# A change to a kernel

A Trainium2 kernel in raw Bass. Each change is traced through the code before it is run; then its result is given, and at the end why.

## The inputs

From the reference program:

~~~python
D_MODEL = 1024
BATCH = 1
SEQ = 256
DEPTH = 2
N_A_LAYERS = DEPTH // 2
N_B_LAYERS = DEPTH - N_A_LAYERS
HEAD_DIM = 64
N_HEADS_A = D_MODEL // HEAD_DIM
WIDTH_A = N_HEADS_A * HEAD_DIM
DECAY_LORA = 64
ICLR_LORA = 64
N_HEADS_B = D_MODEL // HEAD_DIM
WIDTH_B = N_HEADS_B * HEAD_DIM
MOBA_BLOCK = 256
MOBA_TOPK = 3
QUERY_CHUNK = 16
ROPE_THETA = 500000.0
ROPE_DIM = HEAD_DIM // 4
RMS_EPS = 1e-6
GN_EPS = 64e-5
NEG = -1e30
DEPTH_2 = 1
N_META = 16
EPS = 1e-6
BLOCK = 128
D_RNN = D_MODEL
RG_BLOCKS = 8
RG_BS = D_RNN // RG_BLOCKS
CONV_W = 4
RG_C = 8.0
MLA_HEADS = 16
Q_LORA = 384
KV_LORA = 256
QK_NOPE = 64
QK_ROPE = 32
V_DIM = 64
ROPE_BASE = 10000.0
PEER_HEADS = 8
PEER_NKEYS = 128
PEER_EXPERTS = PEER_NKEYS * PEER_NKEYS
PEER_QDIM = 256
PEER_TOPK = 16
IN_SIZES = (D_RNN, D_RNN, Q_LORA, KV_LORA, QK_ROPE, D_MODEL, D_MODEL)
IN_SPLITS = tuple(int(s) for s in np.cumsum(IN_SIZES)[:-1])
D_IN = int(sum(IN_SIZES))
_drawn_inputs = setup_inputs
def setup_inputs(seed=0):
    out = dict(first_inputs(seed))
    for name, value in second_inputs(seed + 1).items():
        if name != "x":
            out[name + "_2"] = value
    return out
def setup_inputs(seed=0):
    import zlib
    import numpy as np
    out = dict(_drawn_inputs(seed))
    spreads = {}
    factors = {'gn_w_a': 3.192,
     'gn_b_a': 3.029,
     'norm_kv': 5.745,
     'k_norm': 6.43,
     'norm_b': 5.958,
     'q_norm_b': 8.0,
     'norm1_g_2': 15.472,
     'rg_ba_2': 64.0,
     'rg_bx_2': 64.0,
     'q_norm_g_2': 34.015,
     'kv_norm_g_2': 41.901,
     'norm2_g_2': 121.979,
     'final_g_2': 183.979,
     'conv_b_2': 8.0}
    for name, (base, spread) in spreads.items():
        noise = np.random.default_rng([zlib.crc32(name.encode()), seed]).standard_normal(out[name].shape)
        drawn = base * np.exp(spread * noise) if base else spread * noise
        out[name] = jnp.asarray(drawn.astype(out[name].dtype))
    for name, factor in factors.items():
        out[name] = (out[name] * factor).astype(out[name].dtype)
    return out
~~~

## The kernel

This version passes the check below. Parts that the changes do not touch are left out, as marked.

~~~python
from contextlib import ExitStack
import numpy as np
import concourse.bass as bass
from concourse import mybir
F32 = mybir.dt.float32
U32 = mybir.dt.uint32
ALU = mybir.AluOpType
ACT = mybir.ActivationFunctionType
AX = mybir.AxisListType
P = 128
D = 1024
KT = D // P
# ... lines 13 to 15 left out
TT = T // P
H = 16
HD = 64
# ... lines 19 to 62 left out
CONST_WIDTHS = [
    ("ident", P), ("ones", P), ("iota", TOPK), ("rope_m", S), ("rope_w", S), ("mask_m", 2 * S), ("meta", 8),
    ("headones", P), ("rotate", P), ("cum_in", P), ("tri", 3 * P), ("ident_c", HD),
    ("level", 6 * HD), ("level_t", 6 * HD), ("cos_b", T), ("sin_b", T), ("mask_b", 2 * T),
# ... lines 67 to 85 left out
def constants():
# ... lines 87 to 103 left out
    strict, incl = i[:, None] < i[None, :], i[:, None] <= i[None, :]
    put("tri", np.concatenate([incl, strict, incl], 1))
# ... lines 106 to 108 left out
    lev = []
    for n in range(6):
        s = 1 << n
        lev.append(((i[:, None] // (2 * s)) == (i[None, :] // (2 * s))) & (i[:, None] // s % 2 == 1) & (i[None, :] // s % 2 == 0))
    put("level", np.concatenate([folded(m) for m in lev], 1))
    put("level_t", np.concatenate([folded(m.T) for m in lev], 1))
# ... lines 115 to 136 left out
def pack_weights(w):
# ... lines 138 to 144 left out
    def tiles(m):
        return m.reshape(-1, P, m.shape[1]).transpose(1, 0, 2).reshape(P, -1)
# ... lines 147 to 167 left out
    for key, width in weight_slots() + first_queries():
# ... lines 169 to 181 left out
        out.append(np.ascontiguousarray(m).reshape(-1))
    return np.concatenate(out)
class Signal:
    def __init__(self, handle):
        self.handle, self.count = handle, 0
    def up(self):
        self.count += 1
        return self.handle, 1
    def dma(self):
        self.count += 16
        return self.handle, 16
class Core:
    def __init__(self, nc, ctx):
# ... lines 195 to 199 left out
        self.banks = [ctx.enter_context(nc.psum_tensor(f"bank{i}", [P, 512], F32)) for i in range(8)]
# ... lines 201 to 211 left out
    def sem(self, name):
        return self.ctx.enter_context(self.nc.semaphore(name))
    def counted(self, name):
        return Signal(self.sem(name))
    def sbuf(self, name, width):
        return self.ctx.enter_context(self.nc.sbuf_tensor(name, [P, width], F32))
    def claim(self, pe, key, b=None):
        if b is None:
            b = self.next_bank
            self.next_bank = (b + 1) % 8
        n = self.bank_full[b].count
        if n:
            pe.wait_ge(self.bank_free[b].handle, n)
        self.bank_at[key] = (b, n + 1)
        self.bank_full[b].count += 1
        return self.banks[b]
    def full(self, key):
        return self.bank_full[self.bank_at[key][0]].handle, 1
    def filled(self, eng, key):
        b, n = self.bank_at[key]
        eng.wait_ge(self.bank_full[b].handle, n)
        return self.banks[b]
    def free(self, key):
        return self.bank_free[self.bank_at[key][0]].handle, 1
    def copied(self, eng, key):
        b, n = self.bank_at[key]
        eng.wait_ge(self.bank_free[b].handle, n)
# ... lines 239 to 245 left out
    def used_now(self, key):
        handle, one = self.weights_used.up()
        self.slot_freed[self.slot_no[key]] = (handle, self.weights_used.count)
# ... lines 249 to 259 left out
    def link(self, eng, name, ins):
        chain = self.chain[name]
        ins.then_inc(*chain.up())
        eng.wait_ge(chain.handle, chain.count)
def tiles(ap, width):
    return ap.rearrange("p (n w) -> p n w", w=width)
def head_bcast(ap, n=H, width=HD):
    return ap.unsqueeze(2).to_broadcast([P, n, width])
# ... lines 268 to 277 left out
def time_mix(nc, core, g, block):
    claim, full, filled, free, copied, link = core.claim, core.full, core.filled, core.free, core.copied, core.link
    cst, vec, rows, small = cst_of(g), vec_of(g), g.rows, g.small
# ... lines 281 to 288 left out
    ar = core.arena[:, 3 * 2048:5 * 2048].rearrange("p (j a t) -> p j a t", j=KT, a=2)
    kT, bT = tiles(unit[5], T), tiles(unit[15], T)
    turned = {"a": ar[:, :, 0, :], "r": ar[:, :, 1, :], "k": kT, "b": bT, "y": kT}
    LA, LB = [tiles(unit[10], P), tiles(unit[13], P)], tiles(core.arena[:, 0:3 * 2048], 3 * P)
    X, TB = tiles(unit[8][:, 0:D], HD), tiles(unit[12][:, D:2 * D], HD)
    XT = [tiles(unit[8][:, D:2 * D], HD), tiles(unit[12][:, 0:D], HD)]
# ... lines 295 to 302 left out
    def span(b):
        return slice(b * HD, (b + 1) * HD)
    def cols(h):
        return slice(h * HD, (h + 1) * HD)
# ... lines 307 to 313 left out
    upto, less_own, before, carry_kept, carry_loaded = (sig(n) for n in ("upto", "less_own", "before", "carry_kept", "carry_loaded"))
    identity_set, started, zeroed, state_ready = sig("identity"), sig("started"), sig("zeroed"), sig("state")
    upper_done, u_up, u_top = (sig(n) for n in ("upper", "u_up", "u_top"))
    upper_at = {}
# ... lines 318 to 320 left out
    def _(pe):
        pe.wait_ge(g.ones_loaded.handle, 16)
        bank = claim(pe, ("ss_a", 0))
        pe.wait_ge(tree_sum.handle, 1)
        nc.tensor.matmul(bank[:, 0:P], cst("ones"), squares[:, 0, 0:P], start=True, stop=True).then_inc(*full(("ss_a", 0)))
        bank = claim(pe, ("ss_a", 1))
# ... lines 327 to 347 left out
        def project(n, name):
            pe.wait_ge(mixed.handle, 4 * KT + n)
            for half in range(2):
                banks = [claim(pe, (name, t, half)) for t in range(TT)]
                for kp in range(KT // 2):
                    key = (name, half, kp)
                    slot = core.weights(pe, key)
                    for t in range(TT):
                        for i in range(2):
                            k = 2 * kp + i
                            mm = nc.tensor.matmul(banks[t][:, :], mix[name][:, k, t * P:(t + 1) * P],
                                                  slot[:, i * 512:(i + 1) * 512], start=k == 0, stop=k == KT - 1)
                        if kp == KT // 2 - 1:
                            mm.then_inc(*full((name, t, half)))
                    if kp < KT // 2 - 1:
                        mm.then_inc(*core.used_now(key))
                    else:
                        core.used_by(key, (name, TT - 1, half))
        for t in range(TT):
            project_keys(t)
        slot = core.weights(pe, "lora")
        low = [claim(pe, ("lora", name))[n * LORA:(n + 1) * LORA, 0:T] for n, name in enumerate(("w", "a"))]
        for k in range(KT):
            for n, name in enumerate(("w", "a")):
                pe.wait_ge(mixed.handle, 2 * KT + 2 * k + n + 1)
                w = slot[:, (n * KT + k) * LORA:(n * KT + k + 1) * LORA]
                mm = nc.tensor.matmul(low[n], w, mix[name][:, k, :], start=k == 0, stop=k == KT - 1)
                if k == KT - 1:
                    mm.then_inc(*full(("lora", name)))
        core.used_by("lora", ("lora", "a"))
        pe.wait_ge(g.lora_loaded.handle, 16)
        pe.wait_ge(ones_set.handle, 1)
        for n, name in enumerate(("w", "a")):
            copied(pe, ("lora", name))
            for t in range(TT):
                for half in range(2):
                    key = ("z", name, t, half)
                    bank = claim(pe, key)
                    w2 = lora2[0:LORA + 1, n * D + half * 512:n * D + (half + 1) * 512]
                    nc.tensor.matmul(bank[:, :], tw[name][0:LORA + 1, t * P:(t + 1) * P], w2,
                                     start=True, stop=True).then_inc(*full(key))
        for n, name in ((1, "v"), (2, "r")):
            project(n, name)
        pe.wait_ge(g.cst_loaded.handle, 16)
        for t in range(TT):
            for half in range(2):
                key = ("cum_in", t, half)
                bank = claim(pe, key)
                nc.tensor.matmul(bank[:, :], cst("cum_in"), tok(SIG, t)[:, half * 512:(half + 1) * 512],
                                 start=True, stop=True).then_inc(*full(key))
        def gate_rows(half, parts):
            for kp in parts:
                if kp == 0:
                    for t in range(TT):
                        claim(pe, ("g", t, half))
                slot = core.weights(pe, ("g", half, kp))
                for t in range(TT):
                    bank = core.banks[core.bank_at["g", t, half][0]]
                    for i in range(2):
                        k = 2 * kp + i
                        mm = nc.tensor.matmul(bank[:, :], mix["g"][:, k, t * P:(t + 1) * P], slot[:, i * 512:(i + 1) * 512],
                                              start=k == 0, stop=k == KT - 1)
                    if kp == KT // 2 - 1:
                        mm.then_inc(*full(("g", t, half)))
                if kp < KT // 2 - 1:
                    mm.then_inc(*core.used_now(("g", half, kp)))
                else:
                    core.used_by(("g", half, kp), ("g", TT - 1, half))
        def pass_gate():
            while core.next_bank in [core.bank_at["g", t, 1][0] for t in range(TT)]:
                core.next_bank = (core.next_bank + 1) % 8
        def turn_rows(t):
            for n, (name, src) in enumerate(zip(turn_names, (KK, R, K, A))):
                pe.wait_ge(scaled.handle, 4 * t + n + 1)
                for quad in range(2):
                    key = ("turn", name, t, quad)
                    pass_gate()
                    bank = claim(pe, key)
                    for i in range(4):
                        j = 4 * quad + i
                        mm = nc.tensor.transpose(bank[:, i * P:(i + 1) * P], tok(src, t)[:, j * P:(j + 1) * P], cst("ident"))
                    mm.then_inc(*full(key))
        pe.wait_ge(mixed.handle, 4 * KT + 3)
        gate_rows(0, range(4))
        gate_rows(1, range(1))
        turn_rows(0)
        gate_rows(1, range(1, 2))
        turn_rows(1)
        gate_rows(1, range(2, 3))
        for quad in range(2):
            copied(pe, ("turn", "b", TT - 1, quad))
# ... lines 439 to 449 stand in the diff
                        mm = nc.tensor.matmul(banks[p][:, i * P:(i + 1) * P], bT[q:q + HD, j, at], ar[q:q + HD, j, 0, at],
# ... lines 451 to 456 stand in the diff
                    pass_gate()
                banks.append(claim(pe, ("lab", c, p)))
            for j in range(KT):
                for b in range(2):
# ... lines 461 to 467 stand in the diff
        def others(c, pair):
            at = slice(c * P, (c + 1) * P)
            banks = [claim(pe, ("lb", c, 2 * pair + p)) for p in range(2)]
            for p in range(2):
                q = p * HD
                nc.tensor.matmul(banks[p][:, 0:P], bT[q:q + HD, pair, at], ar[q:q + HD, pair, 1, at], start=True, stop=True)
            for p in range(2):
# ... lines 475 to 480 stand in the diff
                for b in range(2):
                    mm = nc.tensor.matmul(bank[span(b), cols(j)], lhs(2 * j + p, b), rhs(2 * j + p, b), start=True, stop=True)
                    if j == KT - 1:
                        mm.then_inc(*(full(key) if b else upper_done.up()))
            upper_at[key] = upper_done.count
# ... lines 486 to 502 stand in the diff
                    others(c, 2 * lev - 2)
                    if (c, lev) == (0, 1):
                        pass_gate()
                    others(c, 2 * lev - 1)
                    if (c, lev) == (0, 1):
# ... lines 508 to 519 stand in the diff
            def by_state(bank, which, half, stop):
                for i in range(4):
                    j = 4 * half + i
                    mm = nc.tensor.matmul(bank[:, i * P:(i + 1) * P], ar[:, j, which, at], state[:, j, :], start=False,
                                          stop=stop and i == 3)
                return mm
            heads = [range(8 * half, 8 * half + 8) for half in range(2)]
            for h in range(H - 4, H):
                copied(pe, ("lb", c, h))
            if c == 1:
                pe.wait_ge(state_ready.handle, 2)
            rhs, y, u = {}, {}, {}
            for half in range(2):
                rhs[half] = claim(pe, ("rhs", c, half))
                for i, h in enumerate(heads[half]):
                    mm = nc.tensor.matmul(rhs[half][:, cols(i)], LB[:, h, P:2 * P], tok(V, c)[:, cols(h)], start=i == 0,
                                          stop=c == 0 and i == 7)
                if c == 1:
                    mm = by_state(rhs[half], 0, half, True)
                mm.then_inc(*full(("rhs", c, half)))
            for half in range(2):
                y[half] = claim(pe, ("y", c, half))
            for p in range(2):
                copied(pe, ("dt", c, 5, p))
            for half in range(2):
                copied(pe, ("rhs", c, half))
                u[half] = claim(pe, ("u", c, half))
                for i, h in enumerate(heads[half]):
                    mm = nc.tensor.matmul(u[half][span(0), cols(i)], XT[c][span(0), h, :], RHS[span(0), cols(h)], start=True,
                                          stop=True)
                mm.then_inc(*u_up.up())
            def values(half):
                for i, h in enumerate(heads[half]):
                    nc.tensor.matmul(y[half][:, cols(i)], LB[:, h, 2 * P:3 * P], tok(V, c)[:, cols(h)], start=i == 0, stop=False)
                if c == 1:
                    by_state(y[half], 1, half, False)
            values(0)
            for half in range(2):
                pe.wait_ge(u_top.handle, 2 * c + half + 1)
                bank = claim(pe, ("below", c, half))
                for i, h in enumerate(heads[half]):
                    mm = nc.tensor.matmul(bank[span(1), cols(i)], LA[c][span(0), h, span(1)], U[span(0), cols(h)], start=True,
                                          stop=True)
                mm.then_inc(*full(("below", c, half)))
            values(1)
            for half in range(2):
                copied(pe, ("below", c, half))
                for i, h in enumerate(heads[half]):
                    mm = nc.tensor.matmul(u[half][span(1), cols(i)], XT[c][span(1), h, :], RHS[span(1), cols(h)], start=True,
                                          stop=True)
                mm.then_inc(*full(("u", c, half)))
            if c == 0:
                bank = claim(pe, "state")
            for half in range(2):
                copied(pe, ("u", c, half))
                for i, h in enumerate(heads[half]):
                    mm = nc.tensor.matmul(y[half][:, cols(i)], LB[:, h, 0:P], U[:, cols(h)], start=False, stop=i == 7)
                mm.then_inc(*full(("y", c, half)))
            if c == 0:
                for h in range(H):
                    j, q = place[h]
                    out = bank[q:q + HD, j * HD:(j + 1) * HD]
                    nc.tensor.matmul(out, tok(A, 0)[:, cols(h)], U[:, cols(h)], start=True, stop=False)
                    mm = nc.tensor.matmul(out, tok(K, 0)[:, cols(h)], tok(V, 0)[:, cols(h)], start=False, stop=True)
                mm.then_inc(*full("state"))
        lower(0)
        gate_rows(1, range(3, 4))
        pass_gate()
        invert(0)
        lower(1)
        solve(0)
        invert(1)
        solve(1)
        def turn_y(t):
            pe.wait_ge(y_ready.handle, t + 1)
            for quad in range(2):
                key = ("turn", "y", t, quad)
                bank = claim(pe, key)
                for i in range(4):
                    j = 4 * quad + i
# ... lines 600 to 627 left out
    def _(act):
        act.wait_ge(g.eps_set.handle, 1)
        nc.scalar.activation(g.eps[:, 2:3], g.eps[:, 0:1], ACT.Sqrt)
        for t in range(TT):
            act.wait_ge(g.x_loaded[t].handle, 16)
            for n in range(2):
                at, cols_t = slice(n * KT // 2, (n + 1) * KT // 2), slice(t * P, (t + 1) * P)
# ... lines 635 to 649 left out
        bank = filled(act, ("lora", "w"))
        nc.scalar.activation(tw["w"][0:LORA, :], bank[0:LORA, 0:T], ACT.Tanh).then_inc(*free(("lora", "w")))
        bank = filled(act, ("lora", "a"))
# ... lines 653 to 664 left out
        for t in range(TT):
            for half in range(2):
                at = slice(half * 512, (half + 1) * 512)
# ... lines 668 to 694 left out
        def identity(dst):
            nc.scalar.activation(dst, cst("ident_c").unsqueeze(1).to_broadcast([P, H, HD]), ACT.Copy).then_inc(*identity_set.up())
        def both(key):
            bank = filled(act, key)
            act.wait_ge(upper_done.handle, upper_at[key])
            return bank
        def raise_t(c, lev):
            for p in range(2):
                key = ("t", c, lev, p)
                bank = both(key)
                nc.scalar.activation(TB[:, p::2, :], tiles(bank[:, :], HD), ACT.Copy).then_inc(*free(key))
        def solve(c):
            solved = {half: core.banks[core.bank_at["u", c, half][0]] for half in range(2)}
            at = [slice(half * 512, (half + 1) * 512) for half in range(2)]
# ... lines 709 to 712 left out
            for half in range(2):
                act.wait_ge(u_up.handle, 2 * c + half + 1)
                nc.scalar.activation(U[span(0), at[half]], solved[half][span(0), :], ACT.Copy).then_inc(*u_top.up())
            for half in range(2):
                key = ("u", c, half)
                bank = filled(act, key)
                nc.scalar.activation(U[span(1), at[half]], bank[span(1), :], ACT.Copy).then_inc(*free(key))
# ... lines 720 to 727 left out
        identity(X)
        identity(XT[0])
        identity(XT[1])
        open_gate(1)
        for c in range(TT):
# ... lines 733 to 738 left out
            if c == 0:
                identity(X)
# ... lines 741 to 749 left out
        for quad in range(2):
            copied(act, ("out_a", 0, quad))
            at = slice(4 * quad, 4 * quad + 4)
# ... lines 753 to 761 left out
    def _(dve):
        def lk(ins):
            link(dve, "dve", ins)
        def gain(t):
            at = VEC_AT["norm_a"][0]
            by_feature = g.vec[:, at:at + KT].unsqueeze(2).to_broadcast([P, KT, P])
            dve.wait_ge(g.x_loaded[t].handle, 16)
            lk(nc.vector.tensor_tensor(hn[:, :, t * P:(t + 1) * P], x[:, :, t * P:(t + 1) * P], by_feature, ALU.mult))
        def norm_and_mix(t):
            here = slice(t * P, (t + 1) * P)
            copied(dve, ("ss_a", t))
            lk(nc.vector.reciprocal(rstd[:, here], rstd[:, here]))
# ... lines 774 to 776 left out
            for n in range(4):
                at = slice(2 * n, 2 * n + 2)
                by_token = rstd[:, here].unsqueeze(1).to_broadcast([P, 2, P])
                lk(nc.vector.tensor_tensor(hn[:, at, here], hn[:, at, here], by_token, ALU.mult))
                lk(nc.vector.tensor_tensor(xx[:, at, first:(t + 1) * P], hn[:, at, first - 1:(t + 1) * P - 1],
                                           hn[:, at, first:(t + 1) * P], ALU.subtract))
                for j in (2 * n, 2 * n + 1):
                    ins = nc.vector.scalar_tensor_tensor(out=mix["k"][:, j, here], in0=xx[:, j, here], scalar=vec("mu", 2 * KT + j),
                                                         in1=hn[:, j, here], op0=ALU.mult, op1=ALU.add)
# ... lines 786 to 821 left out
        nc.vector.tensor_reduce(key_norm, tiles(tmp, HD), AX.X, ALU.add).then_inc(*key_squares.up())
        dve.wait_ge(key_squares.handle, 1)
        copied(dve, ("z", "a", 1, 1))
        for t in range(TT):
            ins = nc.vector.scalar_tensor_tensor(out=tok(tmp, t), in0=tok(A, t), scalar=-1.0, in1=rows[1], op0=ALU.add, op1=ALU.mult)
        lk(ins)
        lk(nc.vector.scalar_tensor_tensor(out=K, in0=tmp, scalar=1.0, in1=K, op0=ALU.add, op1=ALU.mult))
        dve.wait_ge(norms.handle, 1)
        lk(nc.vector.tensor_scalar(key_norm, key_norm, 1e-12, None, ALU.max))
        lk(nc.vector.reciprocal(key_norm, key_norm))
        lk(nc.vector.tensor_tensor(tiles(KK, HD), tiles(KK, HD), head_bcast(key_norm, 2 * H), ALU.mult))
        lk(nc.vector.tensor_tensor(A, A, KK, ALU.mult))
        for half in range(2):
            copied(dve, ("r", 1, half))
            at = slice(half * 512, (half + 1) * 512)
            part, r_part, k_part = (tiles(ap, D)[:, :, at] for ap in (tmp, R, K))
            lk(nc.vector.tensor_tensor(part, r_part, k_part, ALU.mult))
            lk(nc.vector.tensor_tensor(part, part, rows[2][:, at].unsqueeze(1).to_broadcast([P, TT, 512]), ALU.mult))
            for t in range(TT):
                ins = nc.vector.tensor_reduce(bonus[:, 16 * t + 8 * half:16 * t + 8 * half + 8], tiles(tok(tmp, t)[:, at], HD), AX.X, ALU.add)
        lk(ins)
        for t in range(TT):
            for half in range(2):
                at = slice(half * 512, (half + 1) * 512)
                dve.wait_ge(upto.handle, 2 * t + half + 1)
                bank = filled(dve, ("cum_in", t, half))
                nc.vector.scalar_tensor_tensor(out=tok(Ep, t)[:, at], in0=tok(SIG, t)[:, at], scalar=-DECAY, in1=bank[:, :],
                                               op0=ALU.mult, op1=ALU.add).then_inc(*less_own.up())
                dve.wait_ge(less_own.handle, 2 * t + half + 1)
                dve.sem_inc(*free(("cum_in", t, half)))
        for t in range(TT):
            dve.wait_ge(before.handle, 2 * (t + 1))
            nc.vector.scalar_tensor_tensor(out=tok(KK, t), in0=tok(KK, t), scalar=-1.0, in1=tok(Ep, t), op0=ALU.mult,
                                           op1=ALU.mult).then_inc(*scaled.up())
            for dst, by in ((R, E), (K, Ei), (A, Ei)):
                nc.vector.tensor_tensor(tok(dst, t), tok(dst, t), tok(by, t), ALU.mult).then_inc(*scaled.up())
        def weigh_gate(half):
            for t in range(TT):
                key = ("g", t, half)
                dve.wait_ge(gate_sigmoid.handle, 2 * half + t + 1)
                bank = filled(dve, key)
                at = tok(G, t)[:, half * 512:(half + 1) * 512]
                nc.vector.tensor_tensor(at, bank[:, :], at, ALU.mult).then_inc(*free(key))
        weigh_gate(0)
        for t in range(TT):
            for name in turn_names:
                key = ("turn", name, t, 0)
                bank = filled(dve, key)
                nc.vector.tensor_copy(turned[name][:, 0:4, t * P:(t + 1) * P], tiles(bank[:, :], P)).then_inc(*free(key))
        dve.wait_ge(carry_loaded.handle, 16)
        lk(nc.vector.reciprocal(small[:, KT:2 * KT], small[:, KT:2 * KT]))
        lk(nc.vector.tensor_tensor(carry, carry, small[:, KT:2 * KT], ALU.mult))
        def centre(t):
            m, y = mean[:, 16 * t:16 * t + 16], tok(A, t)
            copied(dve, ("y", t, 1))
            lk(nc.vector.tensor_reduce(m, tiles(y, HD), AX.X, ALU.add))
            lk(nc.vector.tensor_scalar(m, m, 1.0 / HD, None, ALU.mult))
            nc.vector.tensor_tensor(tiles(y, HD), tiles(y, HD), head_bcast(m), ALU.subtract).then_inc(*centred.up())
        def vary(t):
            dve.wait_ge(y_squared.handle, t + 1)
            nc.vector.tensor_reduce(inv_dev[:, 16 * t:16 * t + 16], tiles(y_squares[t], HD), AX.X, ALU.add)\
              .then_inc(*variance.up())
        def prepare(t):
            extra, gate = tok(K, t), tok(G, t)
            if t == 0:
                filled(dve, "state")
            else:
                copied(dve, ("turn", "b", t, 1))
            dve.wait_ge(g.rows_reloaded.handle, 32)
            lk(nc.vector.tensor_tensor(tiles(extra, HD), tiles(tok(V, t), HD), head_bcast(bonus[:, 16 * t:16 * t + 16]), ALU.mult))
            lk(nc.vector.tensor_tensor(extra, extra, rows[1], ALU.add))
            lk(nc.vector.tensor_tensor(extra, extra, gate, ALU.mult))
            lk(nc.vector.tensor_tensor(gate, gate, rows[0], ALU.mult))
        def finish_y(t):
            d, y = inv_dev[:, 16 * t:16 * t + 16], tok(A, t)
            dve.wait_ge(deviation.handle, t + 1)
            lk(nc.vector.reciprocal(d, d))
            lk(nc.vector.tensor_tensor(tiles(y, HD), tiles(y, HD), head_bcast(d), ALU.mult))
            lk(nc.vector.tensor_tensor(y, y, tok(G, t), ALU.mult))
            nc.vector.tensor_tensor(y, y, tok(K, t), ALU.add).then_inc(*y_ready.up())
        def level(name, lev, rows=slice(0, P)):
# ... lines 903 to 926 stand in the diff
                bank = filled(dve, key)
                nc.vector.tensor_tensor(LB[:, h, :], bank[:, 0:3 * P], cst("tri"), ALU.mult).then_inc(*free(key))
        def raise_x(c, lev):
            for p in range(2):
                for name, dst in (("dx", X), ("dt", XT[c])):
                    if (name, lev) != ("dx", 5):
                        key = (name, c, lev, p)
                        bank = filled(dve, key)
                        dve.wait_ge(upper_done.handle, upper_at[key])
                        nc.vector.copy_predicated(dst[:, p::2, :], level("level" if name == "dx" else "level_t", lev),
                                                  tiles(bank[:, :], HD)).then_inc(*free(key))
        def add_below(c):
            for half in range(2):
                key = ("below", c, half)
                bank = filled(dve, key)
                copied(dve, ("rhs", c, half))
                at = RHS[span(1), half * 512:(half + 1) * 512]
                nc.vector.tensor_tensor(at, at, bank[span(1), :], ALU.add).then_inc(*free(key))
        lower(0)
        weigh_gate(1)
        for c in range(TT):
            if c == 1:
                filled(dve, ("y", 0, 0))
                filled(dve, ("y", 0, 1))
            for lev in range(1, 6):
                if lev < 5:
                    others(c, 2 * lev - 2)
                    others(c, 2 * lev - 1)
                raise_x(c, lev)
                if c == 1 and lev == 2:
                    centre(0)
                if c == 1 and lev == 4:
                    vary(0)
                if (c, lev) in ((0, 3), (1, 1)):
                    prepare(1 - c)
            if c == 0:
                lower(1)
            add_below(c)
            if c == 0:
                bank = filled(dve, "state")
                dve.wait_ge(zeroed.handle, 2)
                for p in range(2):
                    nc.vector.tensor_tensor(state[span(p), :, span(p)], tiles(bank[span(p), :], HD),
                                            head_bcast(carry, KT)[span(p), :, :], ALU.mult).then_inc(*state_ready.up())
                dve.wait_ge(state_ready.handle, 2)
                dve.sem_inc(*free("state"))
            if c == 1:
                finish_y(0)
        def lay(t):
            key = ("turn", "y", t, 0)
            bank = filled(dve, key)
            nc.vector.tensor_copy(turned["y"][:, 0:4, t * P:(t + 1) * P], tiles(bank[:, :], P)).then_inc(*free(key))
        def add_first(quad):
            key = ("out_a", 0, quad)
            bank = filled(dve, key)
            at = x[:, 4 * quad:4 * quad + 4, 0:P]
            nc.vector.tensor_tensor(at, at, tiles(bank[:, :], P), ALU.add).then_inc(*free(key))
        lay(0)
        centre(1)
        vary(1)
        finish_y(1)
        add_first(0)
        lay(1)
        add_first(1)
        def add_square(m):
            sq = g.squares_b[1]
            dve.wait_ge(g.squared_b[1].handle, m + 1)
            lk(nc.vector.tensor_tensor(sq[:, 0, :], sq[:, 0, :], sq[:, m, :], ALU.add))
        def norm_first(j):
            nc.vector.scalar_tensor_tensor(out=g.keys_in[:, j, 0:P], in0=x[:, j, 0:P], scalar=vec("norm_kv", j),
                                           in1=g.rstd_b[:, 0:P], op0=ALU.mult, op1=ALU.mult).then_inc(*g.normed_b.up())
        tree = g.squares_b[0]
        dve.wait_ge(g.squared_b[0].handle, 2)
        lk(nc.vector.tensor_tensor(tree[:, 0:4, :], tree[:, 0:4, :], tree[:, 4:8, :], ALU.add))
        lk(nc.vector.tensor_tensor(tree[:, 0:2, :], tree[:, 0:2, :], tree[:, 2:4, :], ALU.add))
        nc.vector.tensor_tensor(tree[:, 0, :], tree[:, 0, :], tree[:, 1, :], ALU.add).then_inc(*g.summed_b.up())
        for m in range(KT):
            key = ("out_a", 1, m)
            bank = filled(dve, key)
            nc.vector.tensor_tensor(x[:, m, P:T], x[:, m, P:T], bank[:, 0:P], ALU.add).then_inc(*free(key))
# ... lines 1007 to 1018 left out
    def _(pool):
# ... lines 1020 to 1027 left out
        for p in range(2):
            nc.gpsimd.memset(state[span(p), :, span(1 - p)], 0.0).then_inc(*zeroed.up())
# ... lines 1030 to 1032 left out
    def _(sp):
        first = 2 * P
        tiles_in = [(tiles(g.res, S)[:, :, at], tiles(g.res_in, S)[:, :, at]) for at in (slice(0, NM + P), slice(NM + P, S))]
# ... lines 1036 to 1052 left out
def moba(nc, core, g, block):
    claim, full, filled, free, copied, link = core.claim, core.full, core.filled, core.free, core.copied, core.link
    cst, vec = cst_of(g), vec_of(g)
# ... lines 1056 to 1077 left out
    def _(pe):
# ... lines 1079 to 1092 left out
        def project_keys(m, t):
            bank = core.banks[core.bank_at["kb", "pair", 0][0]]
# ... lines 1095 to 1115 left out
        bank = claim(pe, ("ss_b", 1))
# ... lines 1117 to 1130 left out
        for half in range(2):
            banks = [claim(pe, ("vb", t, half)) for t in range(TT)]
            for kp in range(KT // 2):
                key = ("vb", half, kp)
                slot = core.weights(pe, key)
                for t in range(TT):
                    for i in range(2):
                        k = 2 * kp + i
                        mm = nc.tensor.matmul(banks[t][:, :], xn["kb"][:, k, t * P:(t + 1) * P],
# ... lines 1140 to 1151 left out
        def gate_part(n):
# ... lines 1153 to 1156 left out
            bank = core.banks[core.bank_at[key][0]]
# ... lines 1158 to 1166 left out
        def scores(j):
            banks = [claim(pe, ("s_b", 2 * j + p), p) for p in range(2)]
            qT, kT = ([tiles(rotated[name], T)[p * HD:(p + 1) * HD, j, :] for p in range(2)] for name in ("qb", "kb"))
            for p in range(2):
                nc.tensor.matmul(banks[p][:, 0:P], qT[p][:, 0:P], kT[p][:, 0:P], start=True, stop=True)
            for p in range(2):
                nc.tensor.matmul(banks[p][:, P:W3], qT[p][:, P:T], kT[p], start=True, stop=True).then_inc(*full(("s_b", 2 * j + p)))
# ... lines 1174 to 1180 left out
        def weigh(j):
# ... lines 1182 to 1186 left out
            bank = core.banks[core.bank_at[key][0]][:, j % 2 * T:(j % 2 + 1) * T]
# ... lines 1188 to 1195 left out
        def first_out(m, ks):
# ... lines 1197 to 1199 left out
            bank = core.banks[core.bank_at[key][0]]
# ... lines 1201 to 1247 left out
    def _(act):
        bank = filled(act, ("ss_b", 1))
# ... lines 1250 to 1274 left out
        def exps(h):
            act.wait_ge(masked.handle, h + 1)
            for t in range(2):
                at = slice(h * W3, h * W3 + P) if t == 0 else slice(h * W3 + P, (h + 1) * W3)
# ... lines 1279 to 1294 left out
        for quad in range(2):
            copied(act, ("out_b", 0, quad))
            at = slice(4 * quad, 4 * quad + 4)
# ... lines 1298 to 1306 left out
    def _(dve):
# ... lines 1308 to 1322 left out
        def turn(name, p):
            bank = filled(dve, (name, "rot", p))
            cos, sin = (cst(n).unsqueeze(1).to_broadcast([P, 2, T]) for n in ("cos_b", "sin_b"))
# ... lines 1326 to 1330 left out
            dve.wait_ge(rotated_up.handle, rotated_up.count)
# ... lines 1332 to 1343 left out
        def mask(h):
            bank = filled(dve, ("s_b", h))
            for t in range(2):
                at = slice(0, P) if t == 0 else slice(P, W3)
# ... lines 1348 to 1358 left out
        def divide(h):
# ... lines 1360 to 1362 left out
            for t in range(2):
                at = slice(h * W3, h * W3 + P) if t == 0 else slice(h * W3 + P, (h + 1) * W3)
# ... lines 1365 to 1421 left out
def second_mix(nc, core, g, block):
    claim, full, filled, free, copied, link = core.claim, core.full, core.filled, core.free, core.copied, core.link
    cst, vec = cst_of(g), vec_of(g)
# ... lines 1425 to 1471 left out
    def side(h):
        return slice(HD * (h % 2), HD * (h % 2) + HD)
# ... lines 1474 to 1476 left out
    def _(pe):
        def panel(name, m, src, kt, width, first=0, bank=None, last=True, cols=P, at=0):
# ... lines 1479 to 1481 left out
            for k in range(kt):
                mm = nc.tensor.matmul(bank[:, first:first + width], slot[:, at + k * cols:at + (k + 1) * cols], src[:, k, :],
# ... lines 1484 to 1497 left out
        bank = claim(pe, ("ss_c", 1))
# ... lines 1499 to 1511 left out
        bank = claim(pe, "ss_q")
# ... lines 1513 to 1516 left out
        bank = claim(pe, "ss_kv")
# ... lines 1518 to 1528 left out
        for half in range(2):
            slot = core.weights(pe, ("vm", half))
            for n, (at, count) in enumerate(parts):
                key = ("vm", n, half)
                bank = claim(pe, key)
                for k in range(CT):
                    rows = CKV[:, k, at:at + count] if n else META[:, k * P:(k + 1) * P]
# ... lines 1536 to 1579 left out
        def weigh(j):
# ... lines 1581 to 1586 left out
            bank = core.banks[core.bank_at[key][0]]
# ... lines 1588 to 1599 left out
        def fill(n):
# ... lines 1601 to 1604 left out
            else:
                pe.wait_ge(rnn_ready.handle, 1)
                panel("rnn", m, tiles(GR, T), KT, T, bank=core.banks[2]).then_inc(*full(key))
# ... lines 1608 to 1631 left out
        panel("att", 0, OT, KT, T, bank=core.banks[core.bank_at["att", 0][0]]).then_inc(*full(("att", 0)))
# ... lines 1633 to 1644 left out
    def _(act):
        bank = filled(act, ("ss_c", 1))
# ... lines 1647 to 1659 left out
        bank = filled(act, "ss_q")
        nc.scalar.activation(q_dev, bank[:, 0:T], ACT.Sqrt, bias=g.eps[:, 0:1], scale=1.0 / QL).then_inc(*free("ss_q"))
        bank = filled(act, "ss_kv")
# ... lines 1663 to 1670 left out
        for half in range(2):
            at = slice(half * 512, (half + 1) * 512)
# ... lines 1673 to 1702 left out
        def lay_meta(n):
# ... lines 1704 to 1706 left out
            for t, at in enumerate((0, KEYS[0])):
                four = tiles(SC, SW)[:, 4 * n:4 * n + 4, at:at + NM].unsqueeze(1).to_broadcast([P, 2, 4, NM])
# ... lines 1709 to 1733 left out
    def _(dve):
# ... lines 1735 to 1743 left out
        banks = [filled(dve, ("kr", m)) for m in range(2)]
        lk(nc.vector.tensor_tensor(AA[:, 0:S], banks[1][:, 0:S], cst("rope_w"), ALU.mult))
        dve.sem_inc(*free(("kr", 1)))
        nc.vector.tensor_tensor(KR, banks[0][:, 0:S], cst("rope_m"), ALU.mult).then_inc(*free(("kr", 0)))
# ... lines 1748 to 1763 left out
        for j in range(CT):
            ins = nc.vector.tensor_copy(tiles(META[:, j * P:(j + 1) * P], NM), CKV[:, j, 0:NM].unsqueeze(1).to_broadcast([P, P // NM, NM]))
# ... lines 1766 to 1780 left out
        for half in range(2):
            key = ("vm", 0, half)
            bank = filled(dve, key)
            by_head = cst("meta").unsqueeze(2).to_broadcast([P, 8, HD])
# ... lines 1785 to 1864 left out
        for m in range(KT):
            key = ("att", m)
            at = slice(m * T, (m + 1) * T)
# ... lines 1868 to 1879 left out
    def _(pool):
        pool.wait_ge(kr_ready.handle, 1)
        for h in range(2):
            keys = K2[side(h + 1), h::2, :]
            nc.gpsimd.tensor_copy(keys, KR[side(h + 1), :].unsqueeze(1).to_broadcast([HD, KT, S])).then_inc(*k_ready.up())
# ... lines 1885 to 1892 left out
def experts(nc, core, g, block):
    claim, full, filled, free, copied, link = core.claim, core.full, core.filled, core.free, core.copied, core.link
    cst, vec = cst_of(g), vec_of(g)
# ... lines 1896 to 1934 left out
    seat, turn_no, before = [], [], []
    order, uses, latest = list(range(len(free_now))), [0] * len(places), [None] * len(places)
    for i in range(N * TOPK):
# ... lines 1938 to 1942 left out
        order.append(s)
        seat.append(s)
        turn_no.append(uses[s])
        before.append(latest[s])
# ... lines 1947 to 1963 left out
    def parts(n, q):
        i = n * TOPK + 2 * q
        if i + 2 == N * TOPK:
            return [slice(i, i + 1), slice(i + 1, i + 2)]
        return [slice(i, i + 2)]
# ... lines 1969 to 1979 left out
    def _(pe):
# ... lines 1981 to 2049 left out
        for n, (h, t) in enumerate(UNITS):
# ... lines 2051 to 2055 left out
            for q in range(PAIRS):
                for k in (2 * q, 2 * q + 1):
# ... lines 2058 to 2061 left out
                    for b in range(2):
                        mm = nc.tensor.matmul(core.banks[2 * t + b][:, :], diag[i % ND], value_half(i, b),
# ... lines 2064 to 2077 left out
    def _(act):
# ... lines 2079 to 2109 left out
        def square(t, b):
# ... lines 2111 to 2114 left out
            at = slice(b * 512, (b + 1) * 512)
            nc.scalar.activation(half(X2, t)[:, at], core.banks[2 * t + b][:, :], ACT.Square, accum_out=dev[:, 2 * t + b:2 * t + b + 1])\
# ... lines 2117 to 2141 left out
        for n, (h, t) in enumerate(UNITS):
            for q in range(PAIRS):
                for part in parts(n, q):
# ... lines 2145 to 2149 left out
                    act.wait_ge(coef_ready.handle, activated.count)
# ... lines 2151 to 2182 left out
    def _(dve):
        def lk(ins):
            link(dve, "dve", ins)
        def by_row(ap):
            return ap.unsqueeze(2).to_broadcast([P, TOPK, TOPK])
        def by_column(ap):
            return ap.unsqueeze(1).to_broadcast([P, TOPK, TOPK])
# ... lines 2190 to 2198 left out
        def route(n):
# ... lines 2200 to 2213 left out
            for i in range(2):
# ... lines 2215 to 2219 left out
                lk(nc.vector.tensor_reduce(lead if i == 0 else index_f, tiles(w[i], TOPK), AX.X, ALU.add))
# ... lines 2221 to 2229 left out
        def coefficients(part):
            dve.wait_ge(activated.handle, coef_ready.count + 1)
            nc.vector.tensor_tensor(act_out[:, part], act_out[:, part], weight[:, part], ALU.mult).then_inc(*coef_ready.up())
        def weigh_out(t, b):
            dve.wait_ge(final_sq.handle, 2 * t + b + 1)
            dve.wait_ge(row_loaded.handle, 16)
            at = slice(b * 512, (b + 1) * 512)
            nc.vector.tensor_tensor(half(R, t)[:, at], core.banks[2 * t + b][:, :], final_g[:, at], ALU.mult).then_inc(*weighted.up())
# ... lines 2238 to 2263 left out
        gain = g.vec[:, VEC_AT["norm2"][0]:VEC_AT["norm2"][0] + KT].unsqueeze(2).to_broadcast([P, KT, P])
# ... lines 2265 to 2323 left out
    def _(sp):
# ... lines 2325 to 2333 left out
        for n, (t, b) in enumerate(((0, 0), (0, 1), (1, 1))):
            at = slice(b * 512, (b + 1) * 512)
# ... lines 2336 to 2340 left out
def build(nc, names, out, stages=9):
    with ExitStack() as ctx:
# ... lines 2343 to 2345 left out
        g.cst = core.sbuf("cst", CONST_ROOM)[:, :]
# ... lines 2347 to 2359 left out
        g.row = lambda n: names["rows"][n:n + 1, :].to_broadcast([P, D])
# ... lines 2361 to 2407 left out
~~~

## The check

Each version is built for the chip and then run in the instruction-level simulator with its race detector on. The run must end, and the outputs must be finite and agree with the reference within bounds. A version can fail by a data race, a semaphore race, a deadlock, NaN or inf, wrong values, a read of memory that it has not written, or a refusal by the build. The simulator fills memory that was never written with NaN and refuses most reads of bytes that still belong to an earlier tile.

## Change 1, to the kernel above

~~~diff
--- before.py
+++ after.py
@@ -439,11 +439,11 @@
         def lower(c):
             at = slice(c * P, (c + 1) * P)
             for m in range(2):
-                banks = []
-                for p in range(2):
+                banks = {}
+                for p in (1, 0):
                     if not c:
                         pass_gate()
-                    banks.append(claim(pe, ("la", c, p, m)))
+                    banks[p] = claim(pe, ("la", c, p, m))
                 for i in range(4):
                     for p in range(2):
                         j, q = place[8 * m + 2 * i + p]
@@ -451,6 +451,14 @@
                                               start=True, stop=True)
                         if i == 3:
                             mm.then_inc(*full(("la", c, p, m)))
+            if not c:
+                pass_gate()
+            bank = claim(pe, ("own", c))
+            for j in range(KT):
+                for b in range(2):
+                    here = slice(c * P + b * HD, c * P + (b + 1) * HD)
+                    mm = nc.tensor.matmul(bank[span(1 - b), cols(j)], bT[HD:P, j, here], ar[HD:P, j, 0, here], start=True, stop=True)
+            mm.then_inc(*full(("own", c)))
             banks = []
             for p in range(2):
                 if not c:
@@ -461,7 +469,7 @@
                     here = slice(c * P + b * HD, c * P + (b + 1) * HD)
                     for p in range(2):
                         q = p * HD
-                        mm = nc.tensor.matmul(banks[p][span(b), cols(j)], ar[q:q + HD, j, 0, here], bT[q:q + HD, j, here],
+                        mm = nc.tensor.matmul(banks[p][span(1 - b if p else b), cols(j)], ar[q:q + HD, j, 0, here], bT[q:q + HD, j, here],
                                               start=True, stop=True)
                         if (j, b) == (KT - 1, 1):
                             mm.then_inc(*full(("lab", c, p)))
@@ -475,6 +483,16 @@
                 q = p * HD
                 nc.tensor.matmul(banks[p][:, P:3 * P], kT[q:q + HD, pair, at], ar[q:q + HD, pair, :, at], start=True, stop=True)\
                   .then_inc(*full(("lb", c, 2 * pair + p)))
+        def quarters(name, c, lev, lhs, rhs):
+            banks = [claim(pe, (name, c, lev, p)) for p in range(2)]
+            for j in range(KT):
+                for q in range(2):
+                    for p in range(2):
+                        to = 1 - q if p else q
+                        mm = nc.tensor.matmul(banks[p][span(to), cols(j)], lhs(2 * j + p, q), rhs(2 * j + p, q), start=True, stop=True)
+                        if j == KT - 1:
+                            mm.then_inc(*(full((name, c, lev, p)) if q else upper_done.up()))
+                            upper_at[name, c, lev, p] = upper_done.count
         def halves(key, p, lhs, rhs):
             bank = claim(pe, key)
             for j in range(KT):
@@ -486,17 +504,18 @@
         def invert(c):
             def of(tile):
                 return lambda h, b: tile[span(b), h, :]
-            def own(h, b):
-                return LA[c][span(b), h, span(b)]
+            def own(h, q):
+                return LA[c][span(q), h, 0:HD] if h % 2 else LA[c][span(q), h, span(q)]
             for lev in range(1, 6):
                 for p in range(2):
                     if lev == 1:
-                        pe.wait_ge(started.handle, 4 * c + p + 1)
+                        pe.wait_ge(started.handle, 4 * c + 4)
+                        copied(pe, ("own", c))
                     else:
                         copied(pe, ("dx", c, lev - 1, p))
-                    if (c, lev) == (0, 1):
-                        pass_gate()
-                    halves(("t", c, lev, p), p, own, of(X))
+                if (c, lev) == (0, 1):
+                    pass_gate()
+                quarters("t", c, lev, own, of(X))
                 if lev < 5:
                     if (c, lev) == (0, 1):
                         pass_gate()
@@ -508,12 +527,11 @@
                         pass_gate()
                 for p in range(2):
                     copied(pe, ("t", c, lev, p))
-                    if lev == 1:
-                        pe.wait_ge(started.handle, 4 * c + 2 + p + 1)
-                    else:
+                    if lev > 1:
                         copied(pe, ("dt", c, lev - 1, p))
-                    if lev < 5:
-                        halves(("dx", c, lev, p), p, of(XT[c]), of(TB))
+                if lev < 5:
+                    quarters("dx", c, lev, of(XT[c]), of(TB))
+                for p in range(2):
                     halves(("dt", c, lev, p), p, of(TB), of(XT[c]))
         def solve(c):
             at = slice(c * P, (c + 1) * P)
@@ -903,24 +921,36 @@
             mask = cst(name, lev * HD, (lev + 1) * HD).bitcast(U32)[rows, :]
             return mask.unsqueeze(1).to_broadcast([rows.stop - rows.start, KT, HD])
         def lower(c):
-            for p in range(2):
+            def lower_parts(p):
                 for m in range(2):
                     key = ("la", c, p, m)
                     bank = filled(dve, key)
                     nc.vector.tensor_tensor(LA[c][:, 8 * m + p:8 * m + 8:2, :], tiles(bank[:, :], P),
                                             cst("tri", P, 2 * P).unsqueeze(1).to_broadcast([P, 4, P]), ALU.mult).then_inc(*free(key))
+                copied(dve, ("la", c, p, 0))
                 copied(dve, ("la", c, p, 1))
+            def start_transposed(p):
+                dve.wait_ge(identity_set.handle, 4 if c else 3)
+                nc.vector.copy_predicated(XT[c][span(0), p::2, :], level("level_t", 0, span(0)), LA[c][span(0), p::2, span(0)])
+                nc.vector.copy_predicated(XT[c][span(1), p::2, :], level("level_t", 0, span(1)), LA[c][span(1), p::2, span(1)])\
+                  .then_inc(*started.up())
+            lower_parts(1)
+            start_transposed(1)
+            bank = filled(dve, ("own", c))
+            dve.wait_ge(started.handle, 4 * c + 1)
+            for b in range(2):
+                strict = cst("tri", P + b * HD, P + (b + 1) * HD)[span(b), :].unsqueeze(1).to_broadcast([HD, KT, HD])
+                ins = nc.vector.tensor_tensor(LA[c][span(b), 1::2, 0:HD], tiles(bank[span(b), :], HD), strict, ALU.mult)
+            ins.then_inc(*free(("own", c)))
+            lower_parts(0)
+            for p in range(2):
                 key = ("lab", c, p)
                 bank = filled(dve, key)
                 dve.wait_ge(identity_set.handle, 4 if c else 1)
                 nc.vector.copy_predicated(X[:, p::2, :], level("level", 0), tiles(bank[:, :], HD)).then_inc(*free(key))
                 copied(dve, key)
                 dve.sem_inc(*started.up())
-            dve.wait_ge(identity_set.handle, 4 if c else 3)
-            for p in range(2):
-                nc.vector.copy_predicated(XT[c][span(0), p::2, :], level("level_t", 0, span(0)), LA[c][span(0), p::2, span(0)])
-                nc.vector.copy_predicated(XT[c][span(1), p::2, :], level("level_t", 0, span(1)), LA[c][span(1), p::2, span(1)])\
-                  .then_inc(*started.up())
+            start_transposed(0)
         def others(c, pair):
             for h in (2 * pair, 2 * pair + 1):
                 key = ("lb", c, h)
~~~

### Trace

1. The hunks, in order.
 - PE `lower`: the `la` claims go p=1 then p=0. A new bank `("own", c)` takes 16 matmuls of 64x64.
 - `lab`: bank 1 now puts block b on `span(1 - b)`.
 - New `quarters`: two banks, 32 matmuls, with `full` and `upper_done`.
 - PE `invert`: `own` for odd heads reads `LA[c][span(q), h, 0:HD]`. `t` and `dx` go through `quarters`, and `dt` stays on `halves`. The level-1 waits become `started >= 4c+4` plus `copied(("own", c))`.
 - DVE `lower`: split into `lower_parts` and `start_transposed`, with the order of `started` increments changed and a new write into odd `LA` columns 0:64.

2. Do the odd heads still hold matching blocks? Head 2j+1 lies at partitions 64:128 of `bT` and `ar`. In `own`, block b goes to `bank[span(1 - b), cols(j)]`, so `span(0)` holds block 1 and `span(1)` holds block 0. The lhsT is `bT` and the rhs is `ar`, the same orientation as `la`. DVE writes `LA[c][span(b), 1::2, 0:HD]` from `bank[span(b)]`, which is block 1-b. `lab` p=1 puts block b on `span(1 - b)`, so X for odd heads is swapped too.

3. Level 1, odd head, q=0: lhs is `LA[span(0), h, 0:64]` = block 1, rhs is `X[span(0)]` = block 1, and the output goes to `to = 1 - q` = `span(1)`. So TB holds block 1 on `span(1)`, its natural place. For `dx`, q=0: XT block 0 with TB block 0, output to `span(1)`, which is swapped as X needs. `dt` uses TB and XT, both natural. For even heads to=q, as before. Level 3 repeats this pattern, and level 5 ends with natural TB feeding `dt`; there is no `dx` at level 5. `solve` reads XT and `LA[span(0), h, span(1)]`, neither of which is swapped.

4. Masks. `level` comes from `i // s` patterns with 2s at most 64, so both 64-row blocks have the same pattern, whatever is swapped. X starts from `ident_c`, broadcast over heads; one 64-wide identity per half would be the same in both halves, though the folding helper is left out. `cst("tri", P + b * HD, ...)[span(b), :]` is the diagonal block of `strict`, i<j, equal for b=0 and 1. Its shape [64,8,64] matches the bank view and the LA slice.

5. What does the new LA write destroy? In `span(0)` columns 0:64, the diagonal block 0 of odd heads; in `span(1)` columns 0:64, the masked zero block. Block 0 is read earlier by `start_transposed(1)`; `LA[span(1), h, span(1)]` is untouched. The write comes after `dve.wait_ge(started.handle, 4 * c + 1)`. Only the second `copy_predicated` increments, but VectorE is strict FIFO by the Trainium skill's TensorE page, and a wait on the later instruction's completion also covers the earlier reader. The two `la` writes are covered by `copied(dve, ("la", c, p, 0))` and `("la", c, p, 1)`.

6. Count `started`, c=0: `start_transposed(1)` gives 1, awaited before `own`. `lab` 0 gives 2 after its `copied`, `lab` 1 gives 3, and `start_transposed(0)` gives 4. For c=1 these are 5 to 8. PE waits for 4 or 8, so X and all XT are ready; `copied(pe, ("own", c))` covers odd LA, its increment being on the second of two in-order instructions. The removed wait of 4c+2+p+1 before `dx` is at most 4c+4, already met.

7. Semaphores in `quarters`. At j=7: q=0,p=0 raises `upper_done` to n+1 and q=0,p=1 to n+2; at q=1 each bank gets `full`. The table line also runs at q=1, so both keys end at n+2. Is n+2 too early or unreachable for p=0? It is a count reached by the next PE matmul, and nothing on PE waits between. Each bank has one signal from row tile 0 and one from row tile 64, as `halves` had. ACT `both` and DVE `raise_x` look up `(name, c, lev, p)`, the key written here.

8. Tile positions. `own` uses row 64 with column 64 or 0; `quarters` adds row 0/column 64 and row 64/column 0. Old `lab` already used both crossed positions. Do two row tiles meet in one PSUM quadrant? In bank 1 of `quarters`, partitions 64:128 come only from row tile 0 and partitions 0:64 only from row tile 64. In `own` and `lab` one row tile writes each bank. The PSUM page of the Trainium skill lets different quadrants of one bank be accessed together. Every matmul is start and stop at once, so cleared bits cost no sums.

9. Banks in `lower(0)`: two hold the gate, six remain, and seven claims are made: la(1,0), la(0,0), la(1,1), la(0,1), own, lab0, lab1. The seventh lands on la(1,0)'s bank, freed first by DVE. `pass_gate()` precedes each claim. In `invert(0)` level 1 the pass before t's second claim is gone, so t1 could land on a gate bank. Would that block? The claim then waits for `weigh_gate(1)`, which DVE runs straight after `lower(0)`. Its matmuls ended in `gate_rows(1, range(3, 4))`, and `open_gate(1)` precedes ACT's level loop, so the wait is met.

10. DVE now waits for identities before freeing la(0,*) and own. For c=0 the three `identity(...)` lines are consecutive on ACT and contain no wait. For c=1 it waits for the fourth, `identity(X)`, after freeing only la(1,*). PE would stall at `y[0]` if ACT did `solve(0)` first. Lines 733 to 738 are left out, so that order is not printed; nothing shown places `solve` before `identity(X)`.

11. Level loop: at level 2, `copied` of `dx` p=0 and p=1 precedes `t`, and `t` and `dt` copies of both p precede `dx`. Ten claims per level put dt0 and dt1 on the banks of t0 and t1, already freed. DVE takes dx0, dt0, dx1, dt1; PE issues all four without needing a later one freed. TB is rewritten only after the next `t`, which follows the `dt` reads in order on PE.

12. Operands: the new `tensor_tensor` has one PSUM and one SBUF input, both at `span(b)`, and an SBUF output there too. PSUM is read as fp32. `bank` in `own` is written whole, 8x64 columns on both halves, before the read.

13. No fault found. The riskiest new access is the overwrite of odd LA columns 0:64, closed by `dve.wait_ge(started.handle, 4 * c + 1)` and, for PE, by `copied(pe, ("own", c))`. The unseen place of `identity(X)` on ACT is the remaining doubt. The forecast is that the version passes.

Verdict before the run: it passes the check (chance of passing: 88 in 100).

### Result

The version passed the check. It also gave the right result on a Trainium2 chip.

## Why change 1 passed

A near version deadlocked:

~~~text
DeadlockException: Deadlock detected!
simulate(): machine quiescent with 44 timeline(s) still parked — deadlock:
  core 0 I-2247: parked on SemWait { wait: SyncWait { sync_type: semaphore, id: 106, ant_name: Some("bank6_full"), wait_mode: sem_ge_imm, wait_value: Some(4), wait_reg: None }, receive_overhead_ns: 8 }
  core 0 I-2601: parked on SemWait { wait: SyncWait { sync_type: semaphore, id: 104, ant_name: Some("bank4_full"), wait_mode: sem_ge_imm, wait_value: Some(8), wait_reg: None }, receive_overhead_ns: 11 }
[cut]
~~~

From that version to this one:

~~~diff
--- before.py
+++ after.py
@@ -440,9 +440,9 @@
             at = slice(c * P, (c + 1) * P)
             for m in range(2):
-                banks = []
-                for p in range(2):
+                banks = {}
+                for p in (1, 0):
                     if not c:
                         pass_gate()
-                    banks.append(claim(pe, ("la", c, p, m)))
+                    banks[p] = claim(pe, ("la", c, p, m))
                 for i in range(4):
                     for p in range(2):
@@ -452,4 +452,12 @@
                         if i == 3:
                             mm.then_inc(*full(("la", c, p, m)))
+            if not c:
+                pass_gate()
+            bank = claim(pe, ("own", c))
+            for j in range(KT):
+                for b in range(2):
+                    here = slice(c * P + b * HD, c * P + (b + 1) * HD)
+                    mm = nc.tensor.matmul(bank[span(1 - b), cols(j)], bT[HD:P, j, here], ar[HD:P, j, 0, here], start=True, stop=True)
+            mm.then_inc(*full(("own", c)))
             banks = []
             for p in range(2):
@@ -466,12 +474,4 @@
                         if (j, b) == (KT - 1, 1):
                             mm.then_inc(*full(("lab", c, p)))
-            if not c:
-                pass_gate()
-            bank = claim(pe, ("own", c))
-            for j in range(KT):
-                for b in range(2):
-                    here = slice(c * P + b * HD, c * P + (b + 1) * HD)
-                    mm = nc.tensor.matmul(bank[span(1 - b), cols(j)], bT[HD:P, j, here], ar[HD:P, j, 0, here], start=True, stop=True)
-            mm.then_inc(*full(("own", c)))
         def others(c, pair):
             at = slice(c * P, (c + 1) * P)
~~~

While `lower(0)` runs, the two banks of `("g", t, 1)` are still held and `pass_gate()` skips them. That leaves six banks for seven claims, so the seventh must wait for the first claim's bank to be freed.

DVE takes `lower_parts(1)`, then `filled(dve, ("own", c))`, and only afterwards `lower_parts(0)`. In the near version the first claim is la p=0, m=0 and `own` is the seventh. PE's claim of `own` waits for the free that `lower_parts(0)` gives, while DVE waits for `own` to be full before it reaches `lower_parts(0)`. That is a cycle.

Here `bank = claim(pe, ("own", c))` is the fifth claim, on a bank that no earlier claim of `lower(0)` took. `for p in (1, 0):` makes la p=1, m=0 the first claim, so the seventh, `lab` p=1, waits for the bank that DVE frees first. By the code, either edit alone breaks the cycle (not run).

The message shows waits on `bank6_full` and `bank4_full`. One is likely DVE's wait for `own`, the other a waiter behind it; the cut text does not name the pair. The rule is the code's own: a bank's previous holder must be freed without needing the new claim.

The trace in hindsight. The forecast was right. Step 9 decided it: six banks, seven claims, the last on the bank "freed first by DVE". It did not spell out that DVE waits for `own` before `lower_parts(0)`, and step 13 named another access as riskiest.

Step 8 over-reads: "lets different quadrants of one bank be accessed together" is stated for two engines. For TensorE row tiles the PSUM page quotes that they cannot access one bank at the same time, though its measured error is per bank and quadrant. The old `halves` also mixed row tiles in a bank.

Step 11, "Ten claims per level": level 5 makes four, without `others` or `dx`. At c=0, level 1, `pass_gate()` can also skip banks, so dt0 and dt1 need not fall on the banks of t0 and t1.

Steps 4 and 10 leaned on left-out lines. The pass settles step 10's doubt about `identity(X)`.

To carry over. When a claim is added to a rotating set of PSUM banks, count the banks still held and find whose bank each late claim reuses. Then check that the consumer frees that bank before it waits for the new one.
